# Moved transposes of the residual blocks around the two MLP layers: the last two blocks after each projection, and the first two blocks before the recurrent layer

A Trainium2 kernel in raw Bass, reviewed for correctness before it was run.

## The reference

~~~python
import math
import jax, jax.numpy as jnp
from jax import lax
import numpy as np
D_MODEL = 2048
BATCH = 1
SEQ = 256
DEPTH = 2
N_MIXERS = 2
N_ATTN_LAYERS = (DEPTH + 1) // 2
N_REC_LAYERS = DEPTH // 2
N_HEADS = 16
HEAD_DIM = D_MODEL // N_HEADS
MOBA_BLOCK = 256
MOBA_TOPK = 3
Q_CHUNK = 32
NUM_BUCKETS = 32
MAX_DISTANCE = 4096
D_RNN = D_MODEL
N_GATE_BLOCKS = 16
GATE_BLOCK = D_RNN // N_GATE_BLOCKS
CONV_WIDTH = 4
LRU_C = 8.0
D_FF = 4 * D_MODEL
EPS = 1e-6
kernel_name = "moba_rglru_interleaved_trunk"
def rms_norm(x, g):
    xf = x.astype(jnp.float32)
    y = xf * lax.rsqrt(jnp.mean(xf * xf, axis=-1, keepdims=True) + EPS)
    return (y * g.astype(jnp.float32)).astype(x.dtype)
def t5_bucket(dist):
    n = jnp.maximum(dist, 0)
    max_exact = NUM_BUCKETS // 2
    nf = jnp.maximum(n, max_exact).astype(jnp.float32)
    large = max_exact + (jnp.log(nf / max_exact) / math.log(MAX_DISTANCE / max_exact)
                         * (NUM_BUCKETS - max_exact)).astype(jnp.int32)
    large = jnp.minimum(large, NUM_BUCKETS - 1)
    return jnp.where(n < max_exact, n, large)
def moba_attention(x, w_qkv, w_o, rel_bias):
    B, S, _ = x.shape
    n_blocks = -(-S // MOBA_BLOCK)
    s_pad = n_blocks * MOBA_BLOCK
    qkv = (x @ w_qkv).reshape(B, S, 3, N_HEADS, HEAD_DIM)
    qkv = jnp.pad(qkv, ((0, 0), (0, s_pad - S), (0, 0), (0, 0), (0, 0)))
    q, k, v = qkv[:, :, 0], qkv[:, :, 1], qkv[:, :, 2]
    kb = k.reshape(B, n_blocks, MOBA_BLOCK, N_HEADS, HEAD_DIM).transpose(0, 3, 1, 2, 4)
    vb = v.reshape(B, n_blocks, MOBA_BLOCK, N_HEADS, HEAD_DIM).transpose(0, 3, 1, 2, 4)
    k_mean = jnp.mean(kb, axis=3)
    bias_hb = rel_bias.T.astype(jnp.float32)
    n_sel = min(MOBA_TOPK, n_blocks - 1)
    scale = HEAD_DIM ** -0.5
    b_idx = jnp.arange(B)[:, None, None, None]
    h_idx = jnp.arange(N_HEADS)[None, None, :, None]
    blk_ids = jnp.arange(n_blocks)
    offs = jnp.arange(MOBA_BLOCK)
    def chunk(ci):
        start = ci * Q_CHUNK
        cur = start // MOBA_BLOCK
        qc = lax.dynamic_slice_in_dim(q, start, Q_CHUNK, axis=1)
        q_pos = start + jnp.arange(Q_CHUNK)
        k_own = lax.dynamic_index_in_dim(kb, cur, axis=2, keepdims=False)
        v_own = lax.dynamic_index_in_dim(vb, cur, axis=2, keepdims=False)
        s_own = jnp.einsum('bqhd,bhjd->bqhj', qc, k_own).astype(jnp.float32) * scale
        dist_own = q_pos[:, None] - (cur * MOBA_BLOCK + offs)[None, :]
        s_own = s_own + bias_hb[:, t5_bucket(dist_own)].transpose(1, 0, 2)[None]
        s_own = jnp.where((dist_own >= 0)[None, :, None, :], s_own, -jnp.inf)
        if n_sel == 0:
            p = jax.nn.softmax(s_own, axis=-1)
            return jnp.einsum('bqhj,bhjd->bqhd', p.astype(v.dtype), v_own)
        gate = jnp.einsum('bqhd,bhnd->bqhn', qc, k_mean).astype(jnp.float32)
        gate = jnp.where(blk_ids < cur, gate, -jnp.inf)
        _, sel = lax.top_k(gate, n_sel)
        sel_valid = sel < cur
        k_sel = kb[b_idx, h_idx, sel]
        v_sel = vb[b_idx, h_idx, sel]
        s_sel = jnp.einsum('bqhd,bqhkjd->bqhkj', qc, k_sel).astype(jnp.float32) * scale
        dist_sel = q_pos[None, :, None, None, None] - (sel[..., None] * MOBA_BLOCK + offs)
        s_sel = s_sel + bias_hb[h_idx[..., None], t5_bucket(dist_sel)]
        s_sel = jnp.where(sel_valid[..., None], s_sel, -jnp.inf)
        logits = jnp.concatenate([s_own, s_sel.reshape(B, Q_CHUNK, N_HEADS, n_sel * MOBA_BLOCK)], axis=-1)
        p = jax.nn.softmax(logits, axis=-1).astype(v.dtype)
        p_own = p[..., :MOBA_BLOCK]
        p_sel = p[..., MOBA_BLOCK:].reshape(B, Q_CHUNK, N_HEADS, n_sel, MOBA_BLOCK)
        return (jnp.einsum('bqhj,bhjd->bqhd', p_own, v_own)
                + jnp.einsum('bqhkj,bqhkjd->bqhd', p_sel, v_sel))
    out = lax.map(chunk, jnp.arange(s_pad // Q_CHUNK))
    out = out.transpose(1, 0, 2, 3, 4).reshape(B, s_pad, N_HEADS * HEAD_DIM)[:, :S]
    return out @ w_o
def _lin_rec_combine(c1, c2):
    a1, b1 = c1
    a2, b2 = c2
    return a1 * a2, a2 * b1 + b2
def rglru_block(x, w_in, conv_w, conv_b, w_rg, b_rg, w_ig, b_ig, lam, w_out):
    B, S, _ = x.shape
    xz = x @ w_in
    xr, gate = xz[..., :D_RNN], xz[..., D_RNN:]
    xp = jnp.pad(xr, ((0, 0), (CONV_WIDTH - 1, 0), (0, 0)))
    xc = conv_b + sum(xp[:, j:j + S] * conv_w[j] for j in range(CONV_WIDTH))
    xb = xc.reshape(B, S, N_GATE_BLOCKS, GATE_BLOCK)
    r = jax.nn.sigmoid(jnp.einsum('bsnc,ncd->bsnd', xb, w_rg).reshape(B, S, D_RNN) + b_rg)
    i = jax.nn.sigmoid(jnp.einsum('bsnc,ncd->bsnd', xb, w_ig).reshape(B, S, D_RNN) + b_ig)
    log_a = (LRU_C * r.astype(jnp.float32)) * jax.nn.log_sigmoid(lam.astype(jnp.float32))
    a = jnp.exp(log_a)
    b_in = jnp.sqrt(-jnp.expm1(2.0 * log_a)) * (i * xc).astype(jnp.float32)
    _, h = lax.associative_scan(_lin_rec_combine, (a, b_in), axis=1)
    y = h.astype(x.dtype) * jax.nn.gelu(gate)
    return y @ w_out
def squared_relu_mlp(x, w1, w2):
    return jnp.square(jax.nn.relu(x @ w1)) @ w2
def setup_inputs(seed: int = 0) -> dict:
    key = jax.random.key(seed)
    ks = jax.random.split(key, 20)
    f32 = jnp.float32
    nrm = lambda k, shape, s: jax.random.normal(k, shape, f32) * s
    u = jax.random.uniform(ks[13], (N_REC_LAYERS, D_RNN), f32, 0.9, 0.999)
    a0 = u ** (1.0 / LRU_C)
    lam = jnp.log(a0) - jnp.log1p(-a0)
    return {
        "x": nrm(ks[0], (BATCH, SEQ, D_MODEL), 1.0),
        "rel_bias": nrm(ks[1], (NUM_BUCKETS, N_HEADS), 0.5),
        "mix_norm": 1.0 + nrm(ks[2], (DEPTH, D_MODEL), 0.02),
        "mlp_norm": 1.0 + nrm(ks[3], (DEPTH, D_MODEL), 0.02),
        "final_norm": 1.0 + nrm(ks[4], (D_MODEL,), 0.02),
        "attn_w_qkv": nrm(ks[5], (N_ATTN_LAYERS, D_MODEL, 3 * N_HEADS * HEAD_DIM), D_MODEL ** -0.5),
        "attn_w_o": nrm(ks[6], (N_ATTN_LAYERS, N_HEADS * HEAD_DIM, D_MODEL), D_MODEL ** -0.5),
        "rec_w_in": nrm(ks[7], (N_REC_LAYERS, D_MODEL, 2 * D_RNN), D_MODEL ** -0.5),
        "rec_conv_w": nrm(ks[8], (N_REC_LAYERS, CONV_WIDTH, D_RNN), CONV_WIDTH ** -0.5),
        "rec_conv_b": nrm(ks[9], (N_REC_LAYERS, D_RNN), 0.01),
        "rec_w_rg": nrm(ks[10], (N_REC_LAYERS, N_GATE_BLOCKS, GATE_BLOCK, GATE_BLOCK), GATE_BLOCK ** -0.5),
        "rec_b_rg": nrm(ks[11], (N_REC_LAYERS, D_RNN), 0.01),
        "rec_w_ig": nrm(ks[12], (N_REC_LAYERS, N_GATE_BLOCKS, GATE_BLOCK, GATE_BLOCK), GATE_BLOCK ** -0.5),
        "rec_b_ig": nrm(ks[14], (N_REC_LAYERS, D_RNN), 0.01),
        "rec_lambda": lam,
        "rec_w_out": nrm(ks[15], (N_REC_LAYERS, D_RNN, D_MODEL), D_RNN ** -0.5),
        "mlp_w1": nrm(ks[16], (DEPTH, D_MODEL, D_FF), D_MODEL ** -0.5),
        "mlp_w2": nrm(ks[17], (DEPTH, D_FF, D_MODEL), D_FF ** -0.5),
    }
def reference(x, rel_bias, mix_norm, mlp_norm, final_norm, attn_w_qkv, attn_w_o,
              rec_w_in, rec_conv_w, rec_conv_b, rec_w_rg, rec_b_rg, rec_w_ig, rec_b_ig,
              rec_lambda, rec_w_out, mlp_w1, mlp_w2):
    for layer in range(DEPTH):
        h = rms_norm(x, mix_norm[layer])
        j = layer // N_MIXERS
        if layer % N_MIXERS == 0:
            h = moba_attention(h, attn_w_qkv[j], attn_w_o[j], rel_bias)
        else:
            h = rglru_block(h, rec_w_in[j], rec_conv_w[j], rec_conv_b[j], rec_w_rg[j], rec_b_rg[j],
                            rec_w_ig[j], rec_b_ig[j], rec_lambda[j], rec_w_out[j])
        x = x + h
        x = x + squared_relu_mlp(rms_norm(x, mlp_norm[layer]), mlp_w1[layer], mlp_w2[layer])
    return rms_norm(x, final_norm)
_drawn_inputs = setup_inputs
def setup_inputs(seed=0):
    import zlib
    import numpy as np
    out = dict(_drawn_inputs(seed))
    spreads = {}
    factors = {'mix_norm': 3.576,
     'final_norm': 23.732,
     'rec_conv_b': 19.404,
     'rec_b_rg': 169.377,
     'rec_b_ig': 31.142,
     'mlp_norm': 5.136}
    for name, (base, spread) in spreads.items():
        noise = np.random.default_rng([zlib.crc32(name.encode()), seed]).standard_normal(out[name].shape)
        drawn = base * np.exp(spread * noise) if base else spread * noise
        out[name] = __import__('jax').numpy.asarray(drawn.astype(out[name].dtype))
    for name, factor in factors.items():
        out[name] = (out[name] * factor).astype(out[name].dtype)
    return out
~~~

## The kernel before

This version passed the check below.

Parts that the change does not touch are left out, as marked.

~~~python
import math
from contextlib import ExitStack
import numpy as np
import concourse.bass as bass
from concourse import mybir
P = 128
SEQ, D, HEADS, HD, DFF = 256, 2048, 16, 128, 8192
TT = SEQ // P
NB = 512
KT = D // P
UNITS = D // NB
PIECE_KT = 2
PPU = KT // PIECE_KT
CHUNK_KT = 4
CPU_ = KT // CHUNK_KT
RAW_SLOTS = 4
HL_SLOTS = 4
AHEAD = 3
QUARTERS = DFF // D
GH = NB // HD
CONV = 4
EPS = 1e-6
SCALE = HD ** -0.5
MASKED = -1e30
BUCKETS, MAX_DISTANCE = 32, 4096
GELU_C = math.sqrt(2.0 / math.pi)
GELU_K = 0.044715
(V_MIX0, V_MIX1, V_MLP0, V_MLP1, V_CB, V_BR, V_BI, V_LAM, V_W0) = range(9)
V_L2, V_L4, NVEC = 12, 13, 14
VEC_GROUPS = ((V_MIX0, V_CB), (V_CB, V_L2))
# ... lines 31 to 40 left out
def count_uses():
    read, fulls = [0] * 8, [0] * 8
    uses = {}
    def part(keys, iterations=1):
# ... lines 45 to 52 left out
        for b in range(8):
            read[b] += here[b] * iterations
            fulls[b] += here_full[b] * iterations
    def acc(key, bank):
        return [((*key, t), bank + t, True) for t in range(TT)]
    def pair(key, bank):
# ... lines 59 to 61 left out
    def attention(name):
        return [((name, what, h), b, False) for what in ("S", "PT") for h, b in enumerate((6, 7, 4, 5))] + \
               pair((name, "PV"), 4)
    def residual(name, extra):
        keys = list(extra)
        for u in range(UNITS):
            keys += acc((name, "acc", u), 2 * (u % 2))
        return keys + [((name, "xT", r), 6 + r % 2, False) for r in range(KT // 2)]
    def mlp(name):
        keys = []
        for u in range(UNITS):
            keys += acc((name, "w1", u), 2 * (u % 2)) + pair((name, "hT", u), 4 + 2 * (u % 2))
        for u in range(UNITS):
            keys += acc((name, "w2", u), 2 * (u % 2))
        return keys
    def qkv(name, attn):
        return acc((name, "q"), 0) + acc((name, "k"), 2) + attn + acc((name, "v"), 4) + \
            pair((name, "qT"), 6) + pair((name, "kT"), 6)
    def rec(tail):
        return acc(("gate" + tail,), 2) + pair(("xrT" + tail,), 4) + \
            [(("ri" + tail, c), b, False) for c, b in enumerate((6, 7, 4, 5))] + pair(("gT" + tail,), 6)
    part([(("vecs", 0), 0, False), (("vecs", 1), 2, False)] + x_blocks("x0"))
    part(qkv("qkv0", []))
    part(qkv("qkv", attention("attn")), HEADS // GH - 1)
    part(residual("o", attention("attn3")))
    part(mlp("mlp0"), QUARTERS)
    part(x_blocks("x1") + acc(("xr0",), 0))
    part(rec("") + acc(("xr",), 0), UNITS - 1)
    part(rec("3") + residual("out", []))
    part(mlp("mlp1"), QUARTERS)
    return uses
USES = count_uses()
PARTS = [("qkv0", 3, 1), ("qkv", 3, HEADS // GH - 1), ("o", UNITS, 1), ("mlp0", 2 * UNITS, QUARTERS),
         ("xr0", 1, 1), ("rec", 2, UNITS - 1), ("gate3", 1, 1), ("out", UNITS, 1),
         ("mlp1", 2 * UNITS, QUARTERS)]
PIECE0, PIECES = {}, 0
for _name, _units, _times in PARTS:
    PIECE0[_name] = PIECES
    PIECES += _units * _times * PPU
PER_LOOP = {name: units * PPU if times > 1 else 0 for name, units, times in PARTS}
SPLIT0 = {"x0": (0, 0), "attn": (8, 2), "attn3": (14, 0), "o": (16, 0), "mlp0": (24, 8), "x1": (56, 0),
          "": (64, 1), "3": (67, 0), "out": (68, 0), "mlp1": (76, 8)}
SQUARED0 = {"mlp0": (0, 4), "mlp1": (16, 4)}
HEAD0 = {"attn": (0, 4), "attn3": (12, 0)}
GROUP0 = {"": (0, 1), "3": (3, 0)}
REC_LINKS_DVE, REC_LINKS_ACT = 11, 1
LOOP_STEPS = {
    "pe": {0: ["S0", "S1"], 2: ["S2", "S3"], 8: ["T0", "T1"], 9: ["T2", "T3"], 11: ["V0"], 12: ["V1"]},
    "act": {2: ["E0"], 3: ["E1"], 4: ["E2"], 5: ["E3"], 9: ["C0", "C1"], 10: ["C2", "C3"], 12: ["A0"], 13: ["A1"]},
    "dve": {1: ["L0"], 2: ["L1"], 3: ["L2"], 4: ["L3"], 5: ["N0", "N1"], 6: ["N2", "N3"], 12: ["A0"], 13: ["A1"]},
}
TAIL_STEPS = {
    "pe": {-1: ["S0", "S1"], 0: ["S2", "S3"], 4: ["T0", "T1"], 6: ["T2", "T3"], 7: ["V0"], 8: ["V1"]},
    "act": {1: ["E0"], 2: ["E1"], 3: ["E2"], 4: ["E3"], 5: ["C0", "C1"], 7: ["C2", "C3"], 8: ["A0"], 9: ["A1"]},
    "dve": {0: ["L0"], 1: ["L1"], 2: ["L2"], 3: ["L3", "N0"], 4: ["N1"], 5: ["N2", "N3"], 8: ["A0"], 9: ["A1"]},
}
REC_STEPS = {
    "pe": {0: ["xrT"], 6: ["ri"], 9: ["gT"]},
    "act": {0: ["pad"], 6: ["tanh_r"], 7: ["tanh_i", "exp"], 8: ["gate", "tanh_a"], 9: ["sqrt"],
            10: ["g_copy"], 11: ["g_square"], 13: ["g_tanh"], 15: ["y_hi"]},
    "dve": {1: ["conv0"], 2: ["conv1"], 3: ["conv2", "conv3"], 7: ["u"], 9: ["a"], 10: ["b"],
            12: ["g_poly", "scan"], 14: ["gelu", "y"], 15: ["y_lo"]},
}
SPAN = PPU - 2
PROJECTION = [(u, k) for u in (0, 1) for k in range(SPAN)] + [(u, k) for u in (0, 1) for k in range(SPAN, PPU)] + \
    [(u, k) for u in range(2, UNITS) for k in range(PPU)]
DONE = [PROJECTION.index((u, PPU - 1)) for u in range(UNITS)]
def trunk(nc, x, rel_bias, mix_norm, mlp_norm, final_norm, attn_w_qkv, attn_w_o, rec_w_in, rec_conv_w,
          rec_conv_b, rec_w_rg, rec_b_rg, rec_w_ig, rec_b_ig, rec_lambda, rec_w_out, mlp_w1, mlp_w2, out):
    f32, f32r, bf16 = mybir.dt.float32, mybir.dt.float32r, mybir.dt.bfloat16
    ALU, ACT, AX = mybir.AluOpType, mybir.ActivationFunctionType, mybir.AxisListType
    ctx = ExitStack()
    ctx.enter_context(nc.allow_non_contiguous_dma(reason="the small relative-bias table, once"))
    def sb(name, shape, dt=f32):
        return ctx.enter_context(nc.sbuf_tensor(name, shape, dt))
    def sem(name):
        return ctx.enter_context(nc.semaphore(name))
    xs = sb("xs", [P, TT, D])
    xT_hi, xT_lo = (sb(f"xT_{w}", [P, KT, SEQ], f32r) for w in ("hi", "lo"))
    hT_hi, hT_lo = (sb(f"hT_{w}", [P, KT, SEQ], f32r) for w in ("hi", "lo"))
    raw = sb("raw", [P, RAW_SLOTS, CHUNK_KT, NB])
    w_hi, w_lo = (sb(f"w_{w}", [P, HL_SLOTS, PIECE_KT, NB], f32r) for w in ("hi", "lo"))
    nat = sb("nat", [P, 2, TT, NB])
    junk = sb("junk", [P, NB], bf16)
    ident = sb("ident", [P, P])
    vecs = sb("vecs", [P, NVEC, KT])
    gvec = sb("gvec", [P, NVEC - GV0, GH])
    poly = sb("poly", [P, 5, KT])
    sums = sb("sums", [P, 5, TT, UNITS])
    ssum = sb("ssum", [P, 5, TT])
    rms = sb("rms", [P, 5, TT])
    rstd = sb("rstd", [P, 5, TT])
# ... lines 154 to 159 left out
    def tile_of(start, *dims):
        n = int(np.prod(dims))
        flat = scratch[:, start:start + n]
        return flat.rearrange("p (a b) -> p a b", b=dims[1]) if len(dims) == 2 else flat
    qT, kT, V = tile_of(0, GH, SEQ), tile_of(1024, GH, SEQ), tile_of(2048, TT, NB)
    bias = tile_of(3072, HEADS, SEQ)
    probs, probsT = tile_of(7168, GH, 384), tile_of(8704, GH, 384)
    PAD = CONV - 1
# ... lines 168 to 172 left out
    bank = [ctx.enter_context(nc.psum_tensor(f"bank{b}", [P, NB], f32)) for b in range(8)]
    bank_full = [sem(f"bank_full{b}") for b in range(8)]
    bank_read = [sem(f"bank_read{b}") for b in range(8)]
    dist_dram = nc.dram_tensor("dist_dram", (HEADS, P, 384), f32, kind="Internal").ap()
# ... lines 177 to 216 left out
    pool_order = sem("pool_order")
    def number(entry, i):
        return entry[0] + (entry[1] * i if entry[1] else 0)
    def of(key):
        return bank[USES[key][0]]
    def full(eng, key, i=0):
        b, _, _, n, step = USES[key]
        eng.wait_ge(bank_full[b], number((n + 1, step), i))
    def taken(eng, key, i=0):
        b, n, step, _, _ = USES[key]
        eng.wait_ge(bank_read[b], number((n + 1, step), i))
    def free(pe, key, i=0):
        b, n, step, _, _ = USES[key]
        if n:
            pe.wait_ge(bank_read[b], number((n, step), i))
    def piece_no(part, j, i, more=0):
        return number((PIECE0[part] + j + more, PER_LOOP[part]), i)
# ... lines 234 to 237 left out
    class Order:
# ... lines 239 to 247 left out
        def link(self, ins):
            self.n += 1
            ins.then_inc(self.done, 1)
            self.eng.wait_ge(self.done, number((self.base + self.n, self.step), self.i))
    block = ctx.enter_context(nc.Block())
    @block.sync
    def _(sp):
        def chunk(part, j, i, src):
# ... lines 256 to 260 left out
            else:
                k = PIECE_KT
                sp.dma_start(raw[:, 0, 0:k, :], src[:, 0:k, :]).then_inc(first_loaded, 16)
                sp.dma_start(raw[:, 0, k:, :], src[:, k:, :]).then_inc(raw_full[0], 16)
        def unit(part, u, i, w, col, q=None, between=None):
            w = w.rearrange("(q c k p) n -> q c p k n", c=CPU_, k=CHUNK_KT, p=P)
            for c in range(CPU_):
# ... lines 268 to 341 left out
    def _(act):
        order = Order(act, act_order)
        def split_hi(part, j, i):
# ... lines 345 to 356 left out
            act.activation(w_hi[:, p % HL_SLOTS, :, :], raw[:, c % RAW_SLOTS, k:k + PIECE_KT, :], ACT.Copy)\
               .then_inc(hi_split, 1)
        def evacuate(part, u, key, norm, i, to):
            act.wait_ge(used, piece_no(part, (u + 1) * PPU, i))
            act.wait_ge(rstd_ready, norm + 1)
            for t in range(TT):
                reads(act.activation(to[:, t, :], of((*key, t))[:, :], ACT.Copy,
                                     scale=rstd[:, norm, t:t + 1]), (*key, t))
        def hi_gained(key, r, vec, i=0):
# ... lines 366 to 370 left out
            last.then_inc(hi_taken, 1)
        def sum_squares(norm, b):
            for t in range(TT):
                n = (norm * UNITS + b) * TT + t
                if n:
                    act.wait_ge(sums_ready, n)
                act.activation(junk[:, :], xs[:, t, b * NB:(b + 1) * NB], ACT.Square,
                               accum_out=sums[:, norm, t, b:b + 1]).then_inc(sums_ready, 1)
        def root_mean(norm):
            act.wait_ge(ssum_ready, norm + 1)
            act.activation(rms[:, norm, :], ssum[:, norm, :], ACT.Sqrt, scale=1.0 / D, bias=eps[:, :])\
               .then_inc(rms_ready, 1)
# ... lines 383 to 386 left out
        taken(act, ("vecs", 0))
        def left_hi(name, vec, t):
            for r in (2 * t + 2, 2 * t + 3):
                if r < KT // 2:
# ... lines 391 to 406 left out
        def attention_steps(steps, name, i):
            for step in steps:
                what, h = step[0], int(step[1])
                if what == "E":
                    act.wait_ge(logits_ready, number((HEAD0[name][0] + h + 1, HEAD0[name][1]), i))
                    for t, (a, b) in enumerate(((0, P), (P, 384))):
                        last = act.activation(probs[:, h, a:b], probs[:, h, a:b], ACT.Exp,
# ... lines 414 to 419 left out
                if what == "A":
                    key = (name, "PV", h)
                    full(act, key, i)
                    g = i if name == "attn" else HEADS // GH - 1
                    act.activation(hT_hi[:, bass.ds(g * GH + 2 * h, 2), :],
                                   of(key)[:, :].rearrange("p (a b) -> p a b", a=2), ACT.Copy)\
                       .then_inc(hi_taken, 1)
        def qkv_part(part, i):
            for t in range(3 * PPU):
                split_hi(part, t + AHEAD, i)
                if part == "qkv0":
                    start_steps(t)
                else:
                    attention_steps(LOOP_STEPS["act"].get(t, []), "attn", i)
                if t == PPU - 1:
# ... lines 435 to 439 left out
        qkv_part("qkv0", 0)
        with act.Fori(0, HEADS // GH - 1) as i:
            qkv_part("qkv", i)
        def after_block(name, u, norm, vec):
            for r in (2 * u, 2 * u + 1):
                hi_gained((name, "xT", r), r, vec)
            sum_squares(norm, u)
        def projection(name, norm, vec, steps):
            for t in range(UNITS * PPU):
                split_hi(name, t + AHEAD, 0)
                steps(t)
                if t - 3 in DONE:
                    after_block(name, DONE.index(t - 3), norm, vec)
            after_block(name, UNITS - 1, norm, vec)
            root_mean(norm)
        projection("o", 1, V_MLP0, lambda t: attention_steps(TAIL_STEPS["act"].get(t, []), "attn3", 0))
        def mlp_quarter(part, i, norm_after, final):
            for t in range(2 * UNITS * PPU):
                split_hi(part, t + AHEAD, i)
                u, k = divmod(t, PPU)
                if k == PPU - 1 and u < UNITS:
                    taken(act, (part, "w1", u, 1), i)
                    act.activation(nat[:, u % 2, :, :], nat[:, u % 2, :, :], ACT.Square).then_inc(squared, 1)
                if k == 2 and 1 <= u <= UNITS:
                    for r in range(2):
                        key = (part, "hT", u - 1, r)
                        full(act, key, i)
                        act.activation(hT_hi[:, 4 * (u - 1) + 2 * r:4 * (u - 1) + 2 * r + 2, :],
                                       of(key)[:, :].rearrange("p (a b) -> p a b", a=2), ACT.Copy)\
                           .then_inc(hi_taken, 1)
                if final and k == 1 and u > UNITS:
                    taken(act, (part, "w2", u - 1 - UNITS, 1), i)
                    sum_squares(norm_after, u - 1 - UNITS)
        def mlp(part, norm_after):
            with act.Fori(0, QUARTERS - 1) as i:
                mlp_quarter(part, i, norm_after, False)
            mlp_quarter(part, QUARTERS - 1, norm_after, True)
        mlp("mlp0", 2)
        left_hi("x1", V_MIX1, -1)
        for t in range(PPU):
            split_hi("xr0", t + AHEAD, 0)
            left_hi("x1", V_MIX1, t)
            if t == 3:
                sum_squares(2, UNITS - 1)
                root_mean(2)
            if t == PPU - 1:
                evacuate("xr0", 0, ("xr0",), 2, 0, nat[:, 0, :, :])
        def gv(vec, c):
            return gvec[:, vec - GV0, c:c + 1]
        def rec_steps(steps, tail, i):
            for step in steps:
                if step == "pad":
                    for r in range(2):
                        full(act, ("xrT" + tail, r), i)
                        reads(act.activation(xpad[:, 2 * r:2 * r + 2, PAD:],
                                             of(("xrT" + tail, r))[:, :].rearrange("p (a b) -> p a b", a=2),
                                             ACT.Copy), ("xrT" + tail, r))
                if step == "tanh_r":
                    for c in range(GH):
                        full(act, ("ri" + tail, c), i)
                        last = act.activation(t_r[:, c, :], of(("ri" + tail, c))[:, 0:SEQ], ACT.Tanh,
                                              scale=0.5, bias=gv(V_BR, c))
                    order.link(last)
                if step == "tanh_i":
                    for c in range(GH):
                        reads(act.activation(t_i[:, c, :], of(("ri" + tail, c))[:, SEQ:2 * SEQ], ACT.Tanh,
# ... lines 506 to 516 left out
                if step == "sqrt":
                    act.wait_ge(tanh_a_done, number((GROUP0[tail][0] + 1, GROUP0[tail][1]), i))
                    act.activation(root[:, :, :], t_r[:, :, :], ACT.Sqrt, scale=-1.0).then_inc(root_done, 1)
                if step == "gate":
                    part = "gate3" if tail else "rec"
                    evacuate(part, 0, ("gate" + tail,), 2, i, nat[:, 1, :, :])
                if step == "g_copy":
# ... lines 524 to 532 left out
                if step == "g_tanh":
                    act.wait_ge(g_poly_done, number((GROUP0[tail][0] + 1, GROUP0[tail][1]), i))
                    act.activation(g_2[:, :, :], g_2[:, :, :], ACT.Tanh, scale=GELU_C).then_inc(g_tanh_done, 1)
                if step == "y_hi":
                    act.wait_ge(y_ready, number((GROUP0[tail][0] + 1, GROUP0[tail][1]), i))
                    g = UNITS - 1 if tail else i
                    act.activation(hT_hi[:, bass.ds(g * GH, GH), :], g_t[:, :, :], ACT.Copy)\
# ... lines 540 to 565 left out
    def _(dve):
# ... lines 567 to 583 left out
        def lo_plain(key, k, split, i):
            dve.wait_ge(hi_taken, split)
            reads(dve.tensor_tensor(hT_lo[:, k, :], of(key)[:, :].rearrange("p (a b) -> p a b", a=2),
                                    hT_hi[:, k, :].bitcast(f32), ALU.subtract), key)
        def inverse_rms(norm):
            dve.wait_ge(sums_ready, TT * UNITS * (norm + 1))
            dve.reduce_sum(ssum[:, norm, :], sums[:, norm, :, :], AX.X).then_inc(ssum_ready, 1)
            dve.wait_ge(rms_ready, norm + 1)
            dve.reciprocal(rstd[:, norm, :], rms[:, norm, :]).then_inc(rstd_ready, 1)
        def add_to_x(part, pieces, key, b, i):
            dve.wait_ge(used, piece_no(part, pieces, i))
# ... lines 595 to 598 left out
        def take_vecs(n):
# ... lines 600 to 603 left out
            taken(dve, ("vecs", n))
        def left_lo(name, vec, t):
            for r in (2 * t + 2, 2 * t + 3):
                if r < KT // 2:
# ... lines 608 to 638 left out
        def attention_steps(steps, name, i):
            split = SPLIT0[name]
            g = i if name == "attn" else HEADS // GH - 1
            for step in steps:
                what, h = step[0], int(step[1])
                parts = ((0, P), (P, 384))
                if what == "L":
# ... lines 646 to 651 left out
                    reads(ins, key)
                    taken(dve, key, i)
                    for t, (a, b) in enumerate(parts):
                        last = dve.tensor_reduce(stat[:, 0, h, t:t + 1], probs[:, h, a:b], AX.X, ALU.max,
                                                 negate=True)
                    last.then_inc(logits_ready, 1)
                if what == "N":
                    dve.wait_ge(exp_done, number((HEAD0[name][0] + h + 1, HEAD0[name][1]), i))
                    order.link(dve.reciprocal(stat[:, 2, h, :], stat[:, 1, h, :]))
                    for t, (a, b) in enumerate(parts):
                        last = dve.tensor_scalar(probs[:, h, a:b], probs[:, h, a:b], stat[:, 2, h, t:t + 1],
                                                 None, ALU.mult)
                    last.then_inc(probs_ready, 1)
                if what == "A":
                    lo_plain((name, "PV", h), bass.ds(g * GH + 2 * h, 2),
                             number((split[0] + h + 1, split[1]), i), i)
        def copy_heads(key, to, i):
            for r in range(2):
# ... lines 670 to 672 left out
        def qkv_part(part, i):
            for t in range(3 * PPU):
                split_lo(part, t + AHEAD, i)
                if part == "qkv0":
                    start_steps(t)
                else:
                    attention_steps(LOOP_STEPS["dve"].get(t, []), "attn", i)
                if t == 2 * PPU - 2:
                    copy_heads((part, "qT"), qT, i)
                if t == 2 * PPU + 3:
                    copy_heads((part, "kT"), kT, i)
        qkv_part("qkv0", 0)
        dve.wait_ge(bias_loaded, 16)
        with dve.Fori(0, HEADS // GH - 1) as i:
            order.enter(GH, i)
            qkv_part("qkv", i)
            order.leave(HEADS // GH - 1)
        def projection(name, norm, vec, steps):
            for t in range(UNITS * PPU):
                split_lo(name, t + AHEAD, 0)
                steps(t)
                if t - 3 in DONE:
                    u = DONE.index(t - 3)
                    for r in (2 * u, 2 * u + 1):
                        lo_gained((name, "xT", r), r, vec, SPLIT0[name][0] + r)
                if t in DONE:
                    u = DONE.index(t)
                    add_to_x(name, t + 1, (name, "acc", u), u, 0)
            for r in (KT // 2 - 2, KT // 2 - 1):
                lo_gained((name, "xT", r), r, vec, SPLIT0[name][0] + r)
            inverse_rms(norm)
        projection("o", 1, V_MLP0, lambda t: attention_steps(TAIL_STEPS["dve"].get(t, []), "attn3", 0))
        def mlp_quarter(part, norm, i, final=False):
            for t in range(2 * UNITS * PPU):
                split_lo(part, t + AHEAD, i)
                u, k = divmod(t, PPU)
                if k == 2 and 1 <= u <= UNITS:
                    for r in range(2):
                        n = 2 * (u - 1) + r
                        lo_plain((part, "hT", u - 1, r), slice(2 * n, 2 * n + 2),
                                 number((SPLIT0[part][0] + n + 1, SPLIT0[part][1]), i), i)
                if k == PPU - 1 and u < UNITS:
                    dve.wait_ge(used, piece_no(part, (u + 1) * PPU, i))
                    dve.wait_ge(rstd_ready, norm + 1)
                    for b in range(TT):
                        key = (part, "w1", u, b)
                        reads(dve.tensor_scalar(nat[:, u % 2, b, :], of(key)[:, :], rstd[:, norm, b:b + 1],
                                                0.0, ALU.mult, ALU.max), key)
                if k == PPU - 1 and u >= UNITS:
                    add_to_x(part, t + 1, (part, "w2", u - UNITS), u - UNITS, i)
                if final and k == 3 and u > UNITS:
                    b = u - 1 - UNITS
                    dve.wait_ge(gain_loaded, 16)
                    dve.wait_ge(sums_ready, (4 * UNITS + b + 1) * TT)
                    for n in range(TT):
                        last = dve.tensor_tensor(xs[:, n, b * NB:(b + 1) * NB], xs[:, n, b * NB:(b + 1) * NB],
                                                 gain[:, b * NB:(b + 1) * NB], ALU.mult)
                    last.then_inc(gained, 1)
        def mlp(part, norm):
            with dve.Fori(0, QUARTERS - 1) as i:
                mlp_quarter(part, norm, i)
            mlp_quarter(part, norm, QUARTERS - 1, part == "mlp1")
        mlp("mlp0", 1)
        left_lo("x1", V_MIX1, -1)
        for t in range(PPU):
            split_lo("xr0", t + AHEAD, 0)
            left_lo("x1", V_MIX1, t)
            if t == 3:
                dve.memset(xpad[:, :, 0:PAD], 0.0)
                inverse_rms(2)
        def gv(vec, c):
            return gvec[:, vec - GV0, c:c + 1]
        def rec_steps(steps, tail, i):
            g = UNITS - 1 if tail else i
            n = GROUP0[tail]
            for step in steps:
                if step == "conv0":
                    order.link(dve.tensor_copy(gvec[:, :, :], vecs[:, GV0:NVEC, bass.ds(g * GH, GH)]))
                    taken(dve, ("xrT" + tail, 1), i)
                    for c in range(GH):
                        last = dve.tensor_scalar(xc[:, c, :], xpad[:, c, PAD:], gv(V_W0 + PAD, c), gv(V_CB, c),
                                                 ALU.mult, ALU.add)
                    order.link(last)
                if step in ("conv1", "conv2", "conv3"):
                    j = PAD - int(step[4])
                    for c in range(GH):
                        last = dve.scalar_tensor_tensor(xc[:, c, :], xpad[:, c, j:j + SEQ], gv(V_W0 + j, c),
                                                        xc[:, c, :], ALU.mult, ALU.add)
                    if j:
                        order.link(last)
                    else:
                        last.then_inc(conv_done, 1)
                if step == "u":
                    taken(dve, ("ri" + tail, GH - 1), i)
                    order.link(dve.scalar_tensor_tensor(t_i[:, :, :], t_i[:, :, :], 1.0, xc[:, :, :],
                                                        ALU.add, ALU.mult))
                if step == "a":
                    dve.wait_ge(tanh_a_done, number((n[0] + 1, n[1]), i))
                    order.link(dve.scalar_tensor_tensor(xc[:, :, :], e_a[:, :, :], 1.0, t_r[:, :, :],
                                                        ALU.add, ALU.mult))
                    order.link(dve.tensor_scalar(xc[:, :, :], xc[:, :, :], 1.0, None, ALU.add))
                if step == "b":
                    dve.wait_ge(root_done, number((n[0] + 1, n[1]), i))
                    order.link(dve.scalar_tensor_tensor(e_a[:, :, :], e_a[:, :, :], 1.0, root[:, :, :],
                                                        ALU.add, ALU.mult))
# ... lines 778 to 783 left out
                if step == "g_poly":
                    taken(dve, ("gT" + tail, 1), i)
                    dve.scalar_tensor_tensor(g_2[:, :, :], g_2[:, :, :], 1.0, g_t[:, :, :], ALU.add, ALU.mult)\
                       .then_inc(g_poly_done, 1)
                if step == "gelu":
                    dve.wait_ge(g_tanh_done, number((n[0] + 1, n[1]), i))
                    order.link(dve.scalar_tensor_tensor(g_t[:, :, :], g_2[:, :, :], 1.0, g_t[:, :, :],
                                                        ALU.add, ALU.mult))
# ... lines 792 to 794 left out
                if step == "y_lo":
                    dve.wait_ge(hi_taken, number((SPLIT0[tail][0] + 1, SPLIT0[tail][1]), i))
                    dve.tensor_tensor(hT_lo[:, bass.ds(g * GH, GH), :], g_t[:, :, :],
                                      hT_hi[:, bass.ds(g * GH, GH), :].bitcast(f32), ALU.subtract)\
# ... lines 799 to 823 left out
    def _(pe):
        def piece(part, j, i, key, lhs, before=None, k0=None):
            p, k0 = PIECE0[part] + j, j % PPU if k0 is None else k0
            if k0 == 0:
# ... lines 828 to 841 left out
            last.then_inc(used, 1)
        def x_block(key, r):
            free(pe, key)
            for kk in range(2):
# ... lines 846 to 849 left out
            fills(last, key)
        def nat_block(key, slot, i):
            for r in range(2):
                free(pe, (*key, r), i)
# ... lines 854 to 861 left out
        def turn_vecs(n, loads):
# ... lines 863 to 865 left out
            fills(pe.transpose(of(("vecs", n))[:, 0:m], rows[0:m, n, :], ident[0:m, 0:m]), ("vecs", n))
        def left_blocks(name, t):
            for r in (2 * t + 2, 2 * t + 3):
                if r < KT // 2:
# ... lines 870 to 878 left out
        turn_vecs(0, 2)
        left_blocks("x0", -1)
        warm_up(12)
        def attention_steps(steps, name, i):
            for step in steps:
# ... lines 884 to 890 left out
                if what == "T":
                    pe.wait_ge(probs_ready, number((HEAD0[name][0] + h + 1, HEAD0[name][1]), i))
                    for n in range(3):
                        last = pe.transpose(o[:, n * P:(n + 1) * P], probs[:, h, n * P:(n + 1) * P], ident[:, :])
                    fills(last, key)
                if what == "V":
                    for n in range(2):
                        head = 2 * h + n
                        taken(pe, (name, "PT", head), i)
                        cols = slice(head * HD, (head + 1) * HD)
                        pe.matmul(o[:, n * SEQ:(n + 1) * SEQ], V[:, 0, cols], probsT[:, head, 0:SEQ],
                                  start=True, stop=False)
                        last = pe.matmul(o[:, n * SEQ + P:(n + 1) * SEQ], V[:, 1, cols],
                                         probsT[:, head, SEQ:384], start=False, stop=True)
                    fills(last, key)
        def qkv_part(part, i, before=None):
            for t in range(3 * PPU):
                u = t // PPU
                piece(part, t, i, (part, "qkv"[u]), xT, before if u == 0 else None)
                if part == "qkv":
                    attention_steps(LOOP_STEPS["pe"].get(t, []), "attn", i)
                else:
                    left_blocks("x0", t)
                    if t == 2:
                        turn_vecs(1, 5)
                if t == 2 * PPU - 3:
                    taken(pe, (part, "q", 1), i)
                    nat_block((part, "qT"), 0, i)
                if t == 2 * PPU + 2:
                    taken(pe, (part, "k", 1), i)
                    nat_block((part, "kT"), 1, i)
        qkv_part("qkv0", 0, lambda k: taken(pe, ("x0", k)))
        with pe.Fori(0, HEADS // GH - 1) as i:
            qkv_part("qkv", i)
        def projection(name, steps, before):
            for t in range(UNITS * PPU):
                u, k = PROJECTION[t]
                piece(name, t, 0, (name, "acc", u), hT, before if u == 0 else None, k)
                steps(t)
                if t - 2 in DONE:
                    u = DONE.index(t - 2)
                    taken(pe, (name, "acc", u, 1))
                    for r in (2 * u, 2 * u + 1):
                        x_block((name, "xT", r), r)
            taken(pe, (name, "acc", UNITS - 1, 1))
            for r in (KT // 2 - 2, KT // 2 - 1):
                x_block((name, "xT", r), r)
        def o_left(k):
            if k >= PPU - 2:
                taken(pe, ("attn3", "PV", k - (PPU - 2)))
            elif k == 0:
                taken(pe, ("attn", "PV", 1), HEADS // GH - 2)
                taken(pe, ("attn", "PV", 0), HEADS // GH - 2)
        attention_steps(TAIL_STEPS["pe"][-1], "attn3", 0)
        projection("o", lambda t: attention_steps(TAIL_STEPS["pe"].get(t, []), "attn3", 0), o_left)
        def mlp(part, source):
            with pe.Fori(0, QUARTERS) as i:
                for t in range(2 * UNITS * PPU):
                    u, k = divmod(t, PPU)
                    if u < UNITS:
                        piece(part, t, i, (part, "w1", u), xT,
                              (lambda k: taken(pe, (source, "xT", k))) if u == 0 else None)
                    else:
                        piece(part, t, i, (part, "w2", u - UNITS), hT,
                              (lambda k: taken(pe, (part, "hT", k // 2, k % 2), i)) if u == UNITS else None)
                    if k == 1 and 1 <= u <= UNITS:
                        pe.wait_ge(squared, number((SQUARED0[part][0] + u, SQUARED0[part][1]), i))
                        nat_block((part, "hT", u - 1), (u - 1) % 2, i)
        mlp("mlp0", "o")
        left_blocks("x1", -1)
        for t in range(PPU):
            piece("xr0", t, 0, ("xr0",), xT, lambda k: taken(pe, ("x1", k)))
            left_blocks("x1", t)
        def rec_steps(steps, tail, i, staged):
            n = GROUP0[tail]
            for step in steps:
                if step == "xrT":
                    staged()
                    nat_block(("xrT" + tail,), 0, i)
                if step == "ri":
                    pe.wait_ge(gate_w_loaded, number((32 * (n[0] + 1), 32 * n[1]), i))
                    pe.wait_ge(conv_done, number((n[0] + 1, n[1]), i))
                    for c in range(GH):
                        key = ("ri" + tail, c)
                        free(pe, key, i)
                        for m in range(2):
                            last = pe.matmul(of(key)[:, m * SEQ:(m + 1) * SEQ], gate_w[:, m * GH + c, :],
                                             xc[:, c, :], start=True, stop=True)
                        fills(last, key)
                if step == "gT":
                    taken(pe, ("gate" + tail, 1), i)
                    nat_block(("gT" + tail,), 1, i)
        with pe.Fori(0, UNITS - 1) as i:
            for t in range(2 * PPU):
                piece("rec", t, i, ("gate",) if t < PPU else ("xr",), xT)
                rec_steps(REC_STEPS["pe"].get(t, []), "", i,
                          lambda: pe.wait_ge(bank_read[1], number((USES[("xr0", 1)][1] + 1, 1), i)))
        for t in range(PPU):
            piece("gate3", t, 0, ("gate3",), xT)
            rec_steps(REC_STEPS["pe"].get(t, []), "3", 0, lambda: taken(pe, ("xr", 1), UNITS - 2))
        def y_left(k):
            if k % 2 == 0:
                pe.wait_ge(y_split, k // 2 + 1)
        projection("out", lambda t: rec_steps(REC_STEPS["pe"].get(t + PPU, []), "3", 0, None), y_left)
        mlp("mlp1", "out")
    ctx.close()
_OUT = ((1, SEQ, D), "float32")
def kernel(**inputs):
    import concourse.bacc as _bacc
    from concourse.bass_utils import run_bass_kernel_spmd as _run
    names = ["x", "rel_bias", "mix_norm", "mlp_norm", "final_norm", "attn_w_qkv", "attn_w_o", "rec_w_in",
             "rec_conv_w", "rec_conv_b", "rec_w_rg", "rec_b_rg", "rec_w_ig", "rec_b_ig", "rec_lambda",
             "rec_w_out", "mlp_w1", "mlp_w2"]
    nc = _bacc.Bacc("TRN2", target_bir_lowering=False, num_devices=1)
    arrays, args = {}, {}
    for name in names:
        a = np.ascontiguousarray(inputs[name])
        arrays[f"in_{name}_dram"] = a
        args[name] = nc.dram_tensor(f"in_{name}_dram", a.shape, mybir.dt.from_np(a.dtype), kind="ExternalInput").ap()
    out = nc.dram_tensor("out_dram", _OUT[0], mybir.dt.from_np(np.dtype(_OUT[1])), kind="ExternalOutput").ap()
# ... lines 1011 to 1014 left out
~~~

## The change

The change removes two TensorE stalls at layer boundaries. The last two transposed blocks of each projection move behind the first MLP weight piece, so the PE has matmuls to run while VectorE adds the last residual unit. The first two "x1" blocks move from after mlp0 to tick 61 of its last quarter, with ScalarE and VectorE splitting them at tick 62. To allow this, the PE's four-trip MLP loop becomes a peeled first quarter, a two-trip loop and a peeled last quarter.

~~~diff
--- before.py
+++ after.py
@@ -122,8 +122,9 @@
     "dve": {1: ["conv0"], 2: ["conv1"], 3: ["conv2", "conv3"], 7: ["u"], 9: ["a"], 10: ["b"],
             12: ["g_poly", "scan"], 14: ["gelu", "y"], 15: ["y_lo"]},
 }
 SPAN = PPU - 2
+X1_TICK = 2 * UNITS * PPU - 3
 PROJECTION = [(u, k) for u in (0, 1) for k in range(SPAN)] + [(u, k) for u in (0, 1) for k in range(SPAN, PPU)] + \
     [(u, k) for u in range(2, UNITS) for k in range(PPU)]
 DONE = [PROJECTION.index((u, PPU - 1)) for u in range(UNITS)]
 def trunk(nc, x, rel_bias, mix_norm, mlp_norm, final_norm, attn_w_qkv, attn_w_o, rec_w_in, rec_conv_w,
@@ -466,17 +467,18 @@
                         full(act, key, i)
                         act.activation(hT_hi[:, 4 * (u - 1) + 2 * r:4 * (u - 1) + 2 * r + 2, :],
                                        of(key)[:, :].rearrange("p (a b) -> p a b", a=2), ACT.Copy)\
                            .then_inc(hi_taken, 1)
+                if part == "mlp0" and final and t == X1_TICK + 1:
+                    left_hi("x1", V_MIX1, -1)
                 if final and k == 1 and u > UNITS:
                     taken(act, (part, "w2", u - 1 - UNITS, 1), i)
                     sum_squares(norm_after, u - 1 - UNITS)
         def mlp(part, norm_after):
             with act.Fori(0, QUARTERS - 1) as i:
                 mlp_quarter(part, i, norm_after, False)
             mlp_quarter(part, QUARTERS - 1, norm_after, True)
         mlp("mlp0", 2)
-        left_hi("x1", V_MIX1, -1)
         for t in range(PPU):
             split_hi("xr0", t + AHEAD, 0)
             left_hi("x1", V_MIX1, t)
             if t == 3:
@@ -701,9 +703,9 @@
             for r in (KT // 2 - 2, KT // 2 - 1):
                 lo_gained((name, "xT", r), r, vec, SPLIT0[name][0] + r)
             inverse_rms(norm)
         projection("o", 1, V_MLP0, lambda t: attention_steps(TAIL_STEPS["dve"].get(t, []), "attn3", 0))
-        def mlp_quarter(part, norm, i, final=False):
+        def mlp_quarter(part, norm, i, final=False, x1_early=False):
             for t in range(2 * UNITS * PPU):
                 split_lo(part, t + AHEAD, i)
                 u, k = divmod(t, PPU)
                 if k == 2 and 1 <= u <= UNITS:
@@ -717,8 +719,10 @@
                     for b in range(TT):
                         key = (part, "w1", u, b)
                         reads(dve.tensor_scalar(nat[:, u % 2, b, :], of(key)[:, :], rstd[:, norm, b:b + 1],
                                                 0.0, ALU.mult, ALU.max), key)
+                if x1_early and t == X1_TICK + 1:
+                    left_lo("x1", V_MIX1, -1)
                 if k == PPU - 1 and u >= UNITS:
                     add_to_x(part, t + 1, (part, "w2", u - UNITS), u - UNITS, i)
                 if final and k == 3 and u > UNITS:
                     b = u - 1 - UNITS
@@ -730,11 +734,10 @@
                     last.then_inc(gained, 1)
         def mlp(part, norm):
             with dve.Fori(0, QUARTERS - 1) as i:
                 mlp_quarter(part, norm, i)
-            mlp_quarter(part, norm, QUARTERS - 1, part == "mlp1")
+            mlp_quarter(part, norm, QUARTERS - 1, part == "mlp1", part == "mlp0")
         mlp("mlp0", 1)
-        left_lo("x1", V_MIX1, -1)
         for t in range(PPU):
             split_lo("xr0", t + AHEAD, 0)
             left_lo("x1", V_MIX1, t)
             if t == 3:
@@ -931,34 +934,44 @@
                     u = DONE.index(t - 2)
                     taken(pe, (name, "acc", u, 1))
                     for r in (2 * u, 2 * u + 1):
                         x_block((name, "xT", r), r)
-            taken(pe, (name, "acc", UNITS - 1, 1))
-            for r in (KT // 2 - 2, KT // 2 - 1):
-                x_block((name, "xT", r), r)
         def o_left(k):
             if k >= PPU - 2:
                 taken(pe, ("attn3", "PV", k - (PPU - 2)))
             elif k == 0:
                 taken(pe, ("attn", "PV", 1), HEADS // GH - 2)
                 taken(pe, ("attn", "PV", 0), HEADS // GH - 2)
         attention_steps(TAIL_STEPS["pe"][-1], "attn3", 0)
         projection("o", lambda t: attention_steps(TAIL_STEPS["pe"].get(t, []), "attn3", 0), o_left)
-        def mlp(part, source):
-            with pe.Fori(0, QUARTERS) as i:
-                for t in range(2 * UNITS * PPU):
-                    u, k = divmod(t, PPU)
-                    if u < UNITS:
-                        piece(part, t, i, (part, "w1", u), xT,
-                              (lambda k: taken(pe, (source, "xT", k))) if u == 0 else None)
-                    else:
-                        piece(part, t, i, (part, "w2", u - UNITS), hT,
-                              (lambda k: taken(pe, (part, "hT", k // 2, k % 2), i)) if u == UNITS else None)
-                    if k == 1 and 1 <= u <= UNITS:
-                        pe.wait_ge(squared, number((SQUARED0[part][0] + u, SQUARED0[part][1]), i))
-                        nat_block((part, "hT", u - 1), (u - 1) % 2, i)
-        mlp("mlp0", "o")
-        left_blocks("x1", -1)
+        def mlp_quarter(part, source, i, extra=None):
+            for t in range(2 * UNITS * PPU):
+                u, k = divmod(t, PPU)
+                if u < UNITS:
+                    piece(part, t, i, (part, "w1", u), xT,
+                          (lambda k: taken(pe, (source, "xT", k))) if u == 0 else None)
+                else:
+                    piece(part, t, i, (part, "w2", u - UNITS), hT,
+                          (lambda k: taken(pe, (part, "hT", k // 2, k % 2), i)) if u == UNITS else None)
+                if k == 1 and 1 <= u <= UNITS:
+                    pe.wait_ge(squared, number((SQUARED0[part][0] + u, SQUARED0[part][1]), i))
+                    nat_block((part, "hT", u - 1), (u - 1) % 2, i)
+                if extra:
+                    extra(t)
+        def mlp(part, source, last_steps=None):
+            def last_x_blocks(t):
+                if t == 0:
+                    taken(pe, (source, "acc", UNITS - 1, 1))
+                    for r in (KT // 2 - 2, KT // 2 - 1):
+                        x_block((source, "xT", r), r)
+            mlp_quarter(part, source, 0, last_x_blocks)
+            with pe.Fori(1, QUARTERS - 1) as i:
+                mlp_quarter(part, source, i)
+            mlp_quarter(part, source, QUARTERS - 1, last_steps)
+        def first_x1(t):
+            if t == X1_TICK:
+                left_blocks("x1", -1)
+        mlp("mlp0", "o", first_x1)
         for t in range(PPU):
             piece("xr0", t, 0, ("xr0",), xT, lambda k: taken(pe, ("x1", k)))
             left_blocks("x1", t)
         def rec_steps(steps, tail, i, staged):
~~~

## The check

The check is the build for the chip, then a run in the instruction-level simulator with its race detector on. The run must end, and the outputs must be finite and agree with the reference within bounds. The ways it can end:

A. it passes
B. a data race: two accesses to the same memory (SBUF, PSUM or DRAM) that nothing orders, a PSUM bank conflict among them
C. a semaphore race: a wait that different increments can meet, or an increment or clear that is not ordered with a wait and can change what the wait sees
D. deadlock or hang: instructions wait on each other for ever, whether the build finds the cycle, the simulator stops, or the run times out
E. NaN or inf turns up in an output or on the way
F. wrong values: finite, but they differ from the reference by more than the check allows
G. a read of memory that was never written or still holds another tile's data, or an access out of bounds
H. the build refuses the kernel: no space, an operand or instruction that the hardware rules do not allow, or a check of the builder such as low-precision accumulation
I. the chip stops the program with an error

## The review, before the run

**Trip counts.** The PE ran `Fori(0, QUARTERS)`. It now runs quarter 0, `pe.Fori(1, QUARTERS - 1)` and quarter 3. The other loops, such as `act.Fori(0, QUARTERS - 1)` followed by quarter 3, show an exclusive end. The new loop therefore runs i = 1 and 2, which gives four quarters. `number` takes a plain integer as well as a loop register. The 64 pieces per quarter are a multiple of `HL_SLOTS`, so slots stay aligned.

**Late xT blocks: deadlock.**
- PE piece 0 of the MLP needs split 0. Both splitters made splits 0 to 2 before leaving the projection, because tick 31 splits piece 34 of "o".
- Its `before(0)` asks for xT block 0, which VectorE takes at projection tick 16 (`DONE` is 13, 15, 23, 31).
- Banks 0 and 1 were freed by the read of acc unit 2 at tick 23.
- The PE then waits for acc unit 3. VectorE adds it after `used` reaches 32 pieces of "o", which is already issued.
- Blocks 6 and 7 follow. ScalarE and VectorE take them before splitting MLP piece 3, and the PE has no need of piece 3 before the blocks.
- Pieces 6 and 7 still wait for `taken(pe, (source, "xT", k))`. No cycle.

**Late xT blocks: banks.** Blocks 6 and 7 use banks 6 and 7, while the open w1 accumulation holds 0 and 1. VectorE reads unit 3 from banks 2 and 3. Order within each bank is unchanged, so the `USES` numbers hold. The Trainium skill's PSUM page limits the clearing of written-bits to one bank, so the transposes cannot disturb the open sum.

**Early x1 blocks: data.** Blocks 0 and 1 cover xs columns 0 to 511, which are unit 0. VectorE finishes that unit at tick 39 of the last quarter. Later adds write other columns. ScalarE's `sum_squares` only reads xs.

**Early x1 blocks: reuse of xT.** Only w1 pieces read xT, and they end at tick 31. ScalarE writes xT_hi after the block's full wait, and VectorE writes xT_lo after `hi_taken`. Both follow those matmuls. The w2 pieces at ticks 61 to 63 read hT, which these blocks do not touch.

**Early x1 blocks: counts.** `hi_taken` starts mlp0 at 24 and gains 8 per quarter, the last at tick 34. That makes 56, which is `SPLIT0["x1"]`. The two moved blocks take 57 and 58, as before. `sum_squares` runs at ticks 41, 49 and 57, then in xr0 at tick 3, so `sums_ready` keeps its order.

**Early x1 blocks: progress.** PE tick 61 needs split 61, made at tick 58. ScalarE and VectorE at tick 62 first split piece 65, which needs piece 61 used. They then wait for the blocks issued after piece 61. VectorE adds unit 3 at tick 63, after `left_lo`, and that needs only PE piece 63, whose splits exist. No cycle. The moved code runs once per engine: ScalarE tests `part == "mlp0" and final`, VectorE has `x1_early`, the PE has `last_steps`.

**Least trusted place.** The bodies of `left_blocks` and `x_blocks` are not shown. If `left_blocks` waited on w2 unit 3 for every block, tick 61 would hang, since unit 3 needs pieces 62 and 63. The same holds if x1 shared banks 2 or 3 with the open w2 unit 3. The visible schedule argues against both. Blocks are spread two per xr0 tick, which suits a wait per unit. The vecs entry in bank 2 is numbered before x0 but issued at tick 2 after its blocks, which excludes bank 2. Banks 4 to 7 are idle after the hT reads at tick 34.

**Numerics and memory.** The arithmetic, shapes and dtypes are unchanged, and no new buffer is read.

Chances: A 0.88, B 0.02, C 0.02, D 0.05, E 0.00, F 0.01, G 0.01, H 0.01, I 0.00.

Forecast: A.

## The result

The version passed the check.

## Which parts matter

Each of these was run through the same check:

- the change without its part at lines 470 to 470 (from `if final and k == 1 and u > UNITS:`) of the kernel before: deadlocked ("DeadlockException: Deadlock detected! / simulate(): machine quiescent with 21 timeline(s) still parked — deadlock: /   core 0 I-13232: parked on SemWait { wait: SyncWait { sync_type: semaphore, id: 133, ant_name: Some("lo_split"), wait_mode: sem_ge_reg, wait_value: None, wait_reg: Some("SP_tmp_507") }, receive_overhead_ns: 0 }")
- the change without its part at lines 935 to 960 (from `taken(pe, (name, "acc", UNITS - 1, 1))`) of the kernel before: passed the check

## Why

The change moves three things: blocks 6 and 7 of each projection's transposed residual, blocks 0 and 1 of "x1" on the PE, and the splitting of those two blocks on ScalarE and VectorE. It holds because no engine waits for work that stands behind its own wait, and each bank is still used in the counted order.

**Early x1 blocks.** Here the order on VectorE matters most. At tick 62 it runs `split_lo(part, t + AHEAD, i)` for piece 65 and then `left_lo("x1", V_MIX1, -1)`. The add of w2 unit 3 comes only at tick 63. If blocks 0 and 1 needed the read of unit 3, the PE would wait for VectorE's tick 63 while VectorE waited at tick 62 for the blocks.

The second run closes this. It restored every PE line and left the early splits on the other two engines, so the PE issued `left_blocks("x1", -1)` after piece 63. VectorE still stood before its unit 3 add, and the run passed. Blocks 0 and 1 therefore need neither that add nor a bank that unit 3 holds (banks 2 and 3, from `2 * (u % 2)`). The same run shows that pieces 62 and 63 can proceed, since splits reach 65 before the wait.

**The ScalarE split is required.** The first run left out the added `left_hi` call, while the old call after `mlp("mlp0", 2)` stayed deleted. Nobody then split blocks 0 and 1. In code order:
- VectorE reaches `left_lo` at tick 62, where block 0 should need `hi_taken` at 57. The total is 56 after mlp0: 24, and 8 in each of four quarters.
- ScalarE's next increment is block 2, in `left_hi("x1", V_MIX1, t)` at xr0 tick 0.
- The PE fills block 2 in `left_blocks("x1", t)`, after xr0 piece 0. That piece first waits on `taken(pe, ("x1", k))` for block 0, which needs VectorE.

The three wait in a ring. The tool prints one of 21 parked timelines, a wait on `lo_split` with register `SP_tmp_507`. That fits a downstream wait for VectorE's splits. The ring itself is inferred.

**Late projection blocks.** ScalarE and VectorE finish blocks 6 and 7 before splitting MLP piece 3, because projection tick 31 splits only up to piece 2. The PE issues the blocks at `if t == 0:`, after piece 0, so it does not need piece 3. With `t == 3` instead, the PE would need piece 3 before filling the blocks that ScalarE awaits before splitting piece 3 (not run). Pieces 6 and 7 still wait on `taken(pe, (source, "xT", k))`.

**Reuse of xT.** w1 pieces read xT only up to tick 31. The new blocks fill after tick 61, and ScalarE writes after the fill. The Trainium skill's TensorE page says matmuls start and complete in program order, so those reads are over.

**Trips.** Quarter 0, `pe.Fori(1, QUARTERS - 1)` and quarter 3 give four quarters. ScalarE's and VectorE's `Fori(0, QUARTERS - 1)` plus one quarter fix the exclusive end.

**Not settled.** The second run restored both PE moves together, so neither was tried alone. VectorE's part was never left out by itself. No timing is shown, so whether the PE stalls shrank is open.

## On a chip

No chip run is shown, so neither real timing nor results on silicon are known. The Trainium skill's PSUM page says that two engines on one bank and quadrant at once raise an error on the chip. The visible semaphore waits and the simulator's race detector argue against that here, but nothing shown measures it.

## The review in hindsight

The forecast was right. The deciding step was the progress count for the early blocks: at tick 62 the splitters have already made piece 65, and unit 3's add "needs only PE piece 63, whose splits exist". The second run tests a harder case of that count, with the PE issuing the blocks after piece 63, and it passed.

The review named as least trusted the chance that `left_blocks` waits on unit 3, or that x1 shares banks 2 or 3. It argued from schedule spacing and from the vecs entry in bank 2. Bank 3 had no argument of its own beyond the remark that banks 4 to 7 are idle. For blocks 0 and 1 the second run closes both, because VectorE waits for the blocks before it adds unit 3.

The review said the moved code runs once per engine, but did not say that dropping one engine's share would stall the others. The first run shows that it does for ScalarE's share.

## What to carry to other kernels

When work shared by several engines is moved earlier, check that every engine's share is still in its program exactly once: with ScalarE's share missing, this kernel deadlocked, while with the PE's share left at its old place it passed. Write each engine's program order around the new place and check that no engine waits there for something that stands behind a wait which it must itself satisfy, directly or through other engines. Count how far the look-ahead has already run at that point. Where a moved block's bank or guard is unclear, ask whether it needs a read that now comes after the wait.
